# A change to a kernel

A Trainium2 kernel in Tile for eight cores. Each change is traced through the code before it is run; then its result is given, and at the end why.

## The inputs

From the reference program:

~~~python
D_MODEL = 1024
BATCH = 1
SEQ = 1024
DEPTH = 2
GRID_W = 64
CTX_LEN = 256
N_FOURIER_GROUPS = 4
FOURIER_GROUP_DIM = D_MODEL // 8
FOURIER_WIDTH = N_FOURIER_GROUPS * FOURIER_GROUP_DIM
N_SGU_HEADS = 4
SGU_HEAD_DIM = D_MODEL // 8
SGU_WIDTH = N_SGU_HEADS * SGU_HEAD_DIM
CHUNK = 128
EVEN_IN_WIDTH = FOURIER_WIDTH + 2 * SGU_WIDTH
EVEN_OUT_WIDTH = FOURIER_WIDTH + SGU_WIDTH
NA_HEADS = 16
NA_HEAD_DIM = D_MODEL // NA_HEADS
WIN_H = 8
WIN_W = 16
D_FF = 2816
CONV_W = 3
N_MOD = 6
EPS = 1e-6
NEG_INF = -1e30
N_EVEN = (DEPTH + 1) // 2
N_ODD = DEPTH // 2
kernel_name = "hybrid_fourier_sgu_natten_dit"
_drawn_inputs = setup_float32
def setup_float32(seed: int = 0) -> dict:
    key = jax.random.key(0)
    ks = jax.random.split(key, 24)
    nrm = jax.random.normal
    D = D_MODEL
    return {
        "x": nrm(ks[0], (BATCH, SEQ, D), jnp.float32),
        "c": nrm(ks[1], (BATCH, D), jnp.float32),
        "ctx": nrm(ks[2], (BATCH, CTX_LEN, D), jnp.float32),
        "c_ctx": nrm(ks[3], (D,), jnp.float32),
        "norm1_g": 1.0 + 0.1 * nrm(ks[4], (DEPTH, D), jnp.float32),
        "norm2_g": 1.0 + 0.1 * nrm(ks[5], (DEPTH, D), jnp.float32),
        "ada_w": 0.5 * D ** -0.5 * nrm(ks[6], (DEPTH, D, N_MOD * D), jnp.float32),
        "ada_b": 0.02 * nrm(ks[7], (DEPTH, N_MOD * D), jnp.float32),
        "even_w_in": D ** -0.5 * nrm(ks[8], (N_EVEN, D, EVEN_IN_WIDTH), jnp.float32),
        "even_w_s": CHUNK ** -0.5 * nrm(ks[9], (N_EVEN, N_SGU_HEADS, CHUNK, CHUNK), jnp.float32),
        "even_b_s": 1.0 + 0.1 * nrm(ks[10], (N_EVEN, N_SGU_HEADS, CHUNK), jnp.float32),
        "even_w_out": EVEN_OUT_WIDTH ** -0.5 * nrm(ks[11], (N_EVEN, EVEN_OUT_WIDTH, D), jnp.float32),
        "odd_w_qkv": D ** -0.5 * nrm(ks[12], (N_ODD, D, 3 * D), jnp.float32),
        "odd_q_g": 1.0 + 0.1 * nrm(ks[13], (N_ODD, NA_HEAD_DIM), jnp.float32),
        "odd_k_g": 1.0 + 0.1 * nrm(ks[14], (N_ODD, NA_HEAD_DIM), jnp.float32),
        "odd_rpb": 0.1 * nrm(ks[15], (N_ODD, NA_HEADS, 2 * WIN_H - 1, 2 * WIN_W - 1), jnp.float32),
        "odd_w_o": D ** -0.5 * nrm(ks[16], (N_ODD, D, D), jnp.float32),
        "ffn_w_up": D ** -0.5 * nrm(ks[17], (DEPTH, D, 2 * D_FF), jnp.float32),
        "ffn_conv_w": CONV_W ** -0.5 * nrm(ks[18], (DEPTH, CONV_W, D_FF), jnp.float32),
        "ffn_conv_b": 0.02 * nrm(ks[19], (DEPTH, D_FF), jnp.float32),
        "ffn_w_down": D_FF ** -0.5 * nrm(ks[20], (DEPTH, D_FF, D), jnp.float32),
    }
def setup_float32(seed=0):
    import zlib
    import numpy as np
    out = dict(_drawn_inputs(seed))
    spreads = {}
    factors = {'ctx': 2.769,
     'even_b_s': 3.456,
     'odd_q_g': 8.0,
     'odd_k_g': 8.0,
     'odd_rpb': 29.066,
     'ffn_conv_b': 8.0}
    for name, (base, spread) in spreads.items():
        noise = np.random.default_rng([zlib.crc32(name.encode()), seed]).standard_normal(out[name].shape)
        drawn = base * np.exp(spread * noise) if base else spread * noise
        out[name] = __import__('jax').numpy.asarray(drawn.astype(out[name].dtype))
    for name, factor in factors.items():
        out[name] = (out[name] * factor).astype(out[name].dtype)
    return out
def setup_inputs():
    return {k: jnp.asarray(v).astype(jnp.bfloat16) for k, v in setup_float32(0).items()}
~~~

## The kernel

This version passes the check below. Parts that the changes do not touch are left out, as marked.

~~~python
import math
from contextlib import ExitStack
import ml_dtypes
import numpy as np
import concourse.bass as bass
from concourse import mybir
from concourse.kernels.custom_comms.operand import DstId, remote_transfer
from concourse.libnrt import (
    PhysicalAddress,
    get_dma_mask_from_physical,
    logical_to_physical_core_id,
)
BF = mybir.dt.bfloat16
F32 = mybir.dt.float32
AF = mybir.ActivationFunctionType
ALU = mybir.AluOpType
AX = mybir.AxisListType
ALL = ("core_a", "core_b", "hbm")
PAIR = ("core_a", "core_b")
G8 = [list(range(8))]
EPS = 1e-6
NEG = -1e30
def input_shard_spec():
    return {
        "even_w_s": (None, PAIR, None, None),
        "even_b_s": (None, PAIR, None),
        "odd_rpb": (None, ALL, None, None),
        "ffn_conv_w": (None, None, "hbm"),
        "ffn_conv_b": (None, "hbm"),
        "ffn_w_down": (None, "hbm", None),
    }
OFFB = [0, 8, 24, 32]
ROW0 = [0, 4]
def host_tables():
# ... lines 35 to 46 left out
    ang = 2 * np.pi * (np.outer(l, l) % 256) / 256
    t["dftc"] = np.stack([np.cos(ang) / 16.0, -np.sin(ang) / 16.0], 1).reshape(2, 128, 512).astype(bf).copy()
    blk = np.zeros((128, 128), np.float32)
    blk[:64, :64] = 1
# ... lines 51 to 53 left out
    for B in range(4):
# ... lines 55 to 59 left out
    for r in range(8):
# ... lines 61 to 68 left out
        if r < 7:
            mk[r, :, 12 + r + 1] = 1
    t["masks"] = mk
    nm = np.full((8, 128, 12, 32), NEG, np.float32)
    for R in range(2):
        for B in range(4):
            for ri in range(8):
                for ci in range(16):
# ... lines 77 to 82 left out
                    nm[R * 4 + B, ci * 8 + ri][ok] = 0
    t["nmask"] = nm.reshape(8, 128, 384).transpose(1, 0, 2).astype(bf).copy()
    return t
def phys_of(arm, r):
    return logical_to_physical_core_id(arm.logical - arm.logical % 8 + r, arm.node_id_4 & 1, trn_type="TRN2")
def kernel(tc, ins, outs):
    nc = tc.nc
    T = {k: nc.inline_tensor(v, name="tbl_" + k) for k, v in host_tables().items()}
    with (
        tc.sbuf_pool(name="sb", bufs=1) as sb,
        tc.sbuf_pool(name="wk", bufs=2) as wk,
        tc.psum_pool(name="ps", bufs=1) as pp,
        tc.tile_pool(name="dr", bufs=1, space=bass.MemoryType.DRAM) as dr,
    ):
        with tc.manual_schedule(engines={mybir.EngineType.Activation}):
            body(tc, nc, ins, outs, T, sb, wk, pp, dr)
def body(tc, nc, ins, outs, T, sb, wk, pp, dr):
    def big(name):
        return pp.tile([128, 1024], F32, name=name, tag="big", bufs=3)
    def sm(name, dt=F32):
        return pp.tile([128, 512 if dt == F32 else 1024], dt, name=name, tag="sm", bufs=2)
    cur = [None]
    def tl(shape, dt, name, **kw):
        return cur[0].tile(shape, dt, name=name, **kw)
    def tp(shape, dt, name, **kw):
        return sb.tile(shape, dt, name=name, **kw)
    def after(inst, gate, sync=True):
        if gate is not None:
            c = mybir.DependencyClass.Sync if sync else mybir.DependencyClass.NoSync
            tc.add_manual_dep(inst.ins, gate.ins.name, mybir.DependencyInfo(c, mybir.DependencyReason.DATA), reason="order of loads")
        return inst
    mm = nc.tensor.matmul
    pid = nc.sync.partition_id()
# ... lines 116 to 123 left out
    s1a = ExitStack()
    cur[0] = s1a.enter_context(tc.sbuf_pool(name="s1a", bufs=1))
    rFl = tl([128, 8, 130], BF, "rFl")
    rFc = tl([128, 8, 34], BF, "rFc")
# ... lines 128 to 142 left out
    def load_ada(i, gate=None):
        src = ins["ada_w"][i].rearrange("(k p) n -> p k n", p=128)
        ts = tp([128, 8, 256], BF, f"adas{i}", tag="adas")
        tr = tp([128, 8, 512], BF, f"adar{i}", tag="adar")
        def do_s():
            after(nc.sync.dma_start(out=ts[:], in_=src[:, :, bass.ds(pid * 256, 256)]), gate)
        def do_r():
            for h in range(2):
                after(nc.sync.dma_start(out=tr[:, 4 * h:4 * h + 4, :], in_=src[:, 4 * h:4 * h + 4, bass.ds(pid * 512 + 2048, 512)]), gate)
        return (ts, tr), do_s, do_r
    adaw = [None, None]
    adaw[0], do_s, do_r = load_ada(0)
# ... lines 155 to 159 left out
    zp = tl([30, 128], BF, "zp")
    nc.gpsimd.memset(zp[:], 0.0)
    nc.sync.dma_start(out=zp[:, 48:79], in_=ins["odd_rpb"][0].rearrange("h d c -> (h d) c"))
    win = tl([128, 8, 3, 128], BF, "win")
# ... lines 164 to 173 left out
    z2 = tl([128, 736], BF, "z2")
    nc.gpsimd.memset(z2[:], 0.0)
    scr1 = dr.tile([30, 128], BF, name="scr1")
    nc.sync.dma_start(out=scr1[:], in_=zp[:])
    scr2 = dr.tile([128, 736], BF, name="scr2")
    nc.sync.dma_start(out=scr2[:], in_=z2[:])
    s2 = scr2[:]
# ... lines 181 to 185 left out
    bsb = tl([128, 128], BF, "bsb")
    nc.sync.dma_start(out=bsb[:], in_=ins["even_b_s"][0][0:1, :].to_broadcast([128, 128]))
    masks = tp([128, 24], F32, "masks")
    nc.sync.dma_start(out=masks[:], in_=T["masks"][bass.ds(pid, 1), :, :].rearrange("a p n -> (a p) n"))
    def load_sq(name, src, ks, t=None, gate=None):
        if t is None:
            t = tp([128, 8, 1024], BF, name, tag="wsq")
        s = src.rearrange("(k p) n -> p k n", p=128)
        for k in ks:
            after(nc.sync.dma_start(out=t[:, k:k + 2, :], in_=s[:, k:k + 2, :]), gate)
        return t
    wout = load_sq("wout", ins["even_w_out"][0], (4, 6))
    xo = tl([128, 1024], BF, "xo")
# ... lines 199 to 207 left out
        for B in range(4):
# ... lines 209 to 218 left out
    def wup_tile(i, j0):
        pool, tag, bufs = (sb, "wupa", 2) if j0 < 4 else (wupb[0], "wupb", 4)
        return pool.tile([128, 8, 2, 256], BF, name=f"wup{i}_{j0}", tag=tag, bufs=bufs)
    def load_up(i, j0, gate=None):
        s = ins["ffn_w_up"][i].rearrange("(k p) n -> p k n", p=128)
        n = min(2, 11 - j0) * 128
        t = wup_tile(i, j0)
        for gv in range(2):
            after(nc.sync.dma_start(out=t[:, :, gv, 0:n], in_=s[:, :, bass.ds(par * 1408 + gv * 2816 + j0 * 128, n)]), gate)
        return t
    def load_dn(i, gate=None):
        dn = tp([128, 11, 1024], BF, f"wdn{i}", tag="wdn")
        s = ins["ffn_w_down"][i].rearrange("(j p) n -> p j n", p=128)
        for j0, j1 in ((0, 3), (3, 6), (6, 9), (9, 11)):
            after(nc.sync.dma_start(out=dn[:, j0:j1, :], in_=s[:, j0:j1, :]), gate)
        return dn
    ones = tp([128, 128], BF, "ones")
    nc.gpsimd.memset(ones[:], 1.0)
    epst = tp([128, 1], F32, "epst")
    nc.gpsimd.memset(epst[:], EPS)
    vec0 = tp([128, 144], F32, "vec0")
    vec1 = tp([128, 72], F32, "vec1")
# ... lines 241 to 252 left out
    def pair_send(sem, dst, src):
        for arm in tc.SwitchCoreId([mybir.EngineType.Pool], n=128):
            me = arm.logical % 8
            ps, pd = phys_of(arm, me), phys_of(arm, me ^ 1)
            pa = PhysicalAddress.from_phys(pd)
            cc.remote_dma_fused([
                remote_transfer(
                    dst_ids=[DstId(rid=pa.rid, pnc=pa.pnc)],
                    dma_engine_mask=get_dma_mask_from_physical(ps, pd),
                    remote_sem=sem.sem, src=src, dst=dst,
                )
            ])
    def exch(dst, src):
        sem = sems.pop()
        pair_send(sem, dst, src)
        cc.wait_inc(sem, 16, acquire=[dst])
    def bcast(dst, src):
        sem = sems.pop()
        inc = cc.remote_dma_broadcast_einops(dst, src, remote_sem=sem, repeat="R p f -> S p R f")
        return cc.wait_inc(sem, inc, acquire=[dst])
    def a2a(dst, src):
        sem = sems.pop()
        inc = cc.remote_dma_broadcast_einops(dst[:], src[:], remote_sem=sem, rearrange="R p S f -> S p R f")
        return cc.wait_inc(sem, inc, acquire=[dst[:]])
    mods = [tp([128, 2, 48], F32, f"mod{i}") for i in range(2)]
    As = [[tp([128, 2, 8], F32, f"A{i}_{n}") for n in range(2)] for i in range(2)]
    def ada_mm(i, part, mloc, o):
        nm, base = (2, 0) if part == 0 else (4, 2)
        p = sm(f"pada{i}{part}")
        for m in range(nm):
            for k in range(8):
                mm(p[:, 2 * m:2 * m + 2], lhsT=adaw[i][part][:, k, m * 128:(m + 1) * 128], rhs=svec[:, k, :], start=(k == 0), stop=(k == 7))
        nc.vector.tensor_copy(mloc[:, o:o + nm, :], p[:, 0:2 * nm].rearrange("p (m v) -> p m v", v=2))
    def ada_put(i, part, e):
        nm, base = (2, 0) if part == 0 else (4, 16)
        b = vec0[:, 48 + 48 * i + base:48 + 48 * i + base + 8 * nm].rearrange("p (r m) -> p r m", r=8)
        for v in range(2):
            o = mods[i][:, v, base:base + 8 * nm].rearrange("p (r m) -> p r m", r=8)
            nc.vector.tensor_tensor(o, e.rearrange("p r (m v) -> p r m v", v=2)[:, :, :, v], b, op=ALU.add)
    def ada_A(i, n):
        a = As[i][n]
        sc = mods[i][:, :, 8 + 24 * n:16 + 24 * n]
        g = vec0[:, 16 + 16 * n + 8 * i:24 + 16 * n + 8 * i]
        nc.vector.tensor_scalar(a[:], sc, 1.0, None, op0=ALU.add)
        return nc.vector.tensor_tensor(a[:], a[:], g.unsqueeze(1).to_broadcast([128, 2, 8]), op=ALU.mult)
    def sh(i, n, v):
        return mods[i][:, v, 24 * n:24 * n + 8]
    def gate(i, n, v):
        return mods[i][:, v, 16 + 24 * n:24 + 24 * n]
    mls = tl([128, 2, 2], F32, "mls")
    ada_mm(0, 0, mls, 0)
# ... lines 304 to 309 left out
    def rows_norm(i):
        nc.scalar.activation(rst[:, i:i + 1], ss[:, i:i + 1], AF.Ln, bias=epst[:], scale=1.0 / 1024)
        nc.scalar.activation(rst[:, i:i + 1], rst[:, i:i + 1], AF.Exp, scale=-0.5)
        nc.vector.tensor_scalar(xn[:, i, :], xhf[:, i, :], rst[:, i:i + 1], None, op0=ALU.mult)
    for i in range(5):
        junk = wk.tile([128, 1024], BF, name="junk", tag="qrr")
# ... lines 316 to 320 left out
    for k in range(8):
# ... lines 322 to 324 left out
        for a, b, v, on_act in ((0, 512, 0, k % 2), (512, 640, 1, 1 - k % 2)):
            if on_act:
                nc.scalar.activation(hT[:, k, a:b], p[:, a:b], AF.Identity, scale=A0[0][:, v, k:k + 1], bias=sh(0, 0, v)[:, k:k + 1])
            else:
                nc.vector.tensor_scalar(hT[:, k, a:b], p[:, a:b], A0[0][:, v, k:k + 1], sh(0, 0, v)[:, k:k + 1], op0=ALU.mult, op1=ALU.add)
    pf = big("pf")
    for k in range(8):
        for a, b in ((0, 512), (512, 640)):
            mm(pf[:, a:b], lhsT=win[:, k, 0, :], rhs=hT[:, k, a:b], start=(k == 0), stop=(k == 7))
    fT = tl([128, 640], BF, "fT", tag="fT")
    nc.vector.tensor_copy(fT[:], pf[:, 0:640])
    pv = big("pv")
    for i in range(5):
        for k in range(8):
            mm(pv[:, i * 128:(i + 1) * 128], lhsT=hT[:, k, i * 128:(i + 1) * 128], rhs=win[:, k, 2, :], start=(k == 0), stop=(k == 7))
    pu = big("pu")
    for a, b in ((0, 512), (512, 640)):
        for k in range(8):
# ... lines 343 to 350 left out
    vss = tl([128, 5], F32, "vss")
    nc.vector.tensor_reduce(vss[:], vsq[:], axis=AX.X, op=ALU.add)
    nc.scalar.activation(vss[:], vss[:], AF.Ln, bias=epst[:], scale=1.0 / 128)
    vr = tl([128, 5], F32, "vr")
    nc.scalar.activation(vr[:], vss[:], AF.Exp, scale=-0.5)
    vc = tl([128, 5, 128], BF, "vc")
    nc.vector.tensor_tensor(vc[:], vg[:], vr[:].unsqueeze(2).to_broadcast([128, 5, 128]), op=ALU.mult)
    fcs = tl([128, 5, 256], BF, "fcs")
    for i0 in (0, 2, 4):
# ... lines 360 to 367 left out
    nc.vector.tensor_copy(wsT[:], p[:, 0:128])
    pF = big("pF")
    for q in range(2):
        for i in range(4):
# ... lines 372 to 375 left out
    for i in range(4):
        mm(pFc[:, 256:257], lhsT=fcs[:, i, 0:128], rhs=alt[:], start=(i == 0), stop=(i == 3))
    pS = big("pS")
    for i in range(5):
        mm(pS[:, i * 128:(i + 1) * 128], lhsT=vc[:, i, :], rhs=wsT[:], start=True, stop=True)
# ... lines 381 to 384 left out
    for t in (Gl, Gc, Fl, Fc):
        nc.gpsimd.memset(t[:], 0.0)
    S_ = tl([128, 512], F32, "S_")
    nc.scalar.copy(S_[:], pF[:, 512:1024])
    nc.vector.tensor_tensor(Fl[:, 0:4, 1:129], pF[:, 0:512].rearrange("p (s w) -> p s w", w=128), S_[:].rearrange("p (s w) -> p s w", w=128), op=ALU.add)
    def rev(t, start, dims):
        a = t[:, 0:512]
        return bass.AP(a.tensor, a.offset + start, [list(a.ap[0])] + dims)
    nc.vector.tensor_tensor(Fl[:, 4, 2:129], rev(pF, 511, [[-1, 127]]), rev(S_, 511, [[-1, 127]]), op=ALU.subtract)
    nc.vector.tensor_tensor(Fl[:, 5:8, 1:129], rev(pF, 384, [[-128, 3], [-1, 128]]), rev(S_, 384, [[-128, 3], [-1, 128]]), op=ALU.subtract)
    nc.scalar.copy(Fl[:, 4, 1:2], pFc[:, 256:257])
    nc.scalar.copy(Fc[:, :, 1:33], pFc[:, 0:256].rearrange("p (s w) -> p s w", w=32))
    for t, w in ((Fl, 128), (Fc, 32)):
        nc.gpsimd.tensor_copy(t[:, 1:8, 0:1], t[:, 0:7, w:w + 1])
        nc.gpsimd.tensor_copy(t[:, 0:7, w + 1:w + 2], t[:, 1:8, 1:2])
    a2a(rFl, Fl)
    a2a(rFc, Fc)
    sg = tl([128, 5, 128], F32, "sg", tag="vsq")
    nc.vector.tensor_tensor(sg[:], pS[:, 0:640].rearrange("p (a b) -> p a b", b=128), bsb[:].unsqueeze(1).to_broadcast([128, 5, 128]), op=ALU.add)
    gg = tl([128, 640], BF, "gg", tag="fT")
    nc.vector.tensor_tensor(gg[:], sg[:].rearrange("p a b -> p (a b)"), uT[:], op=ALU.mult)
    for t, w, base in ((Gl, 128, 0), (Gc, 32, 512)):
        n = 4 * w
        for hf in range(2):
            src = gg[:, base:base + n]
            m = masks[:, hf:hf + 1]
            s4 = src.rearrange("p (s w) -> p s w", w=w)
            nc.vector.tensor_scalar(t[:, 4 * hf:4 * hf + 4, 1:w + 1], s4, m, None, op0=ALU.mult)
            if hf == 0:
                nc.vector.tensor_scalar(t[:, 1:5, 0:1], s4[:, :, w - 1:w], m, None, op0=ALU.mult)
                nc.vector.tensor_scalar(t[:, 0:3, w + 1:w + 2], s4[:, 1:4, 0:1], m, None, op0=ALU.mult)
            else:
                nc.vector.tensor_scalar(t[:, 5:8, 0:1], s4[:, 0:3, w - 1:w], m, None, op0=ALU.mult)
                nc.vector.tensor_scalar(t[:, 3:7, w + 1:w + 2], s4[:, :, 0:1], m, None, op0=ALU.mult)
# ... lines 419 to 433 left out
    for k in range(8):
        nc.tensor.transpose(p[:, k * 128:(k + 1) * 128], xo[:, k * 128:(k + 1) * 128], ident[:])
    nc.scalar.copy(xT[:, :, 1:129], p[:].rearrange("p (k n) -> p k n", n=128))
    p = sm("pxc", BF)
    for k in range(8):
        nc.tensor.transpose(p[:, k * 34:(k + 1) * 34], xc[:, k * 128:(k + 1) * 128], ident[0:34, 0:34])
        nc.tensor.transpose(p[:, 512 + k * 2:512 + (k + 1) * 2], xh[:, k * 128:(k + 1) * 128], ident[0:2, 0:2])
    nc.scalar.copy(xT[:, :, 130:164], p[:, 0:272].rearrange("p (k n) -> p k n", n=34))
    hv = p[:, 512:528].rearrange("p (k n) -> p k n", n=2)
    nc.scalar.copy(xT[:, :, 0:1], hv[:, :, 0:1])
    nc.scalar.copy(xT[:, :, 129:130], hv[:, :, 1:2])
    aT = tl([128, 8, 164], BF, "aT")
    for o, (rl, rc) in ((4, (rGl, rGc)), (0, (rFl, rFc))):
        vl = rl[:].rearrange("p (g e) f -> p g e f", e=2)
        vcx = rc[:].rearrange("p (g e) f -> p g e f", e=2)
        nc.vector.tensor_tensor(aT[:, o:o + 4, 0:130], vl[:, :, 0, :], vl[:, :, 1, :], op=ALU.add)
        aT_done = nc.vector.tensor_tensor(aT[:, o:o + 4, 130:164], vcx[:, :, 0, :], vcx[:, :, 1, :], op=ALU.add)
    def fm_stats(sq, W, nm, outs_, col=False):
        p = sm("pst" + nm)
        for k in range(8):
            mm(p[:, 0:W], lhsT=ones[:], rhs=sq[:, k, :], start=(k == 0), stop=(k == 7))
        if col:
            for k in range(8):
                mm(p[:, W:W + 1], lhsT=sq[:, k, 0:128], rhs=ones[:, 0:1], start=(k == 0), stop=(k == 7))
            W += 1
        lv = wk.tile([128, 164], F32, name="lv", tag="lv", bufs=1)
        nc.scalar.activation(lv[:, 0:W], p[:, 0:W], AF.Ln, bias=epst[:], scale=1.0 / 1024)
        for dst, a, b in outs_:
            nc.scalar.activation(dst, lv[:, a:b], AF.Exp, scale=-0.5)
    def halo_fix(dst, nsh, k0, k1, cols):
        for c, mc, v in cols:
            nc.vector.scalar_tensor_tensor(dst[:, k0:k1, c], dst[:, k0:k1, c], masks[:, mc:mc + 1], nsh[:, v, mc - 2, k0:k1], op0=ALU.mult, op1=ALU.add)
    def make_nsh(i, nm):
        nsh = tp([128, 2, 2, 8], F32, nm)
        for v in range(2):
            for e in range(2):
                nc.gpsimd.tensor_scalar(nsh[:, v, e, :], sh(i, 1, v), masks[:, 20 + e:21 + e], -1.0, op0=ALU.mult, op1=ALU.mult)
        return nsh
    def proj_res(i, w, a, W, segs, x, h, hp, rv, nsh, cols, nm):
        nv = len(segs)
        sq = tl([128, 8, W], BF, "sq" + nm, tag="sq")
        for v in range(nv):
            nc.gpsimd.tensor_copy(h[:, :, W + v], sh(i, 1, v))
        for m0 in range(0, 8, 2):
            p = big("py" + nm)
            for m in (m0, m0 + 1):
                c = (m - m0) * 512
                for k in (4, 5, 6, 7, 0, 1, 2, 3):
                    mm(p[:, c:c + W], lhsT=w[:, k, m * 128:(m + 1) * 128], rhs=a[:, k, :], start=(k == 4), stop=(k == 3))
            for m in (m0, m0 + 1):
                c = (m - m0) * 512
                for s0, s1, v, _ in segs:
                    nc.vector.scalar_tensor_tensor(x[:, m, s0:s1], p[:, c + s0:c + s1], gate(i, 0, v)[:, m:m + 1], x[:, m, s0:s1], op0=ALU.mult, op1=ALU.add)
                    nc.scalar.activation(h[:, m, s0:s1], x[:, m, s0:s1], AF.Identity, scale=As[i][1][:, v, m:m + 1])
                nc.gpsimd.tensor_tensor(sq[:, m, :], x[:, m, :], x[:, m, :], op=ALU.mult)
            if m0 in (2, 6):
                halo_fix(h, nsh, m0 - 2, m0 + 2, cols)
                f = lambda t: t[:, m0 - 2:m0 + 2, :].rearrange("p a b -> p (a b)")
                exch(f(hp), f(h))
        fm_stats(sq, W, nm, [(rv[:, 0, :], 0, W)])
        for c, mc, v in cols:
            nc.vector.tensor_scalar(rv[:, 0, c:c + 1], rv[:, 0, c:c + 1], masks[:, mc:mc + 1], masks[:, mc + 18:mc + 19], op0=ALU.mult, op1=ALU.add)
        exch(rv[:, 1, :], rv[:, 0, :])
    seg0 = [(0, 130, 0, 0), (130, 164, 1, 130)]
# ... lines 498 to 509 left out
    wb = ExitStack()
    wupb[0] = wb.enter_context(tc.sbuf_pool(name="wupb", bufs=1, reuse_waits="tile"))
    s2a = wb.enter_context(tc.sbuf_pool(name="s2a", bufs=1, reuse_waits="tile"))
    hall = [s2a.tile([128, 8, 2, 160], BF, name=f"hall{i}", tag=f"hall{i}") for i in range(4)]
    rvall = s2a.tile([128, 8, 161], F32, name="rvall")
    xbr = s2a.tile([128, 8, 16], F32, name="xbr")
    rO = s2a.tile([128, 8, 130], BF, name="rO")
    hpar1 = s2a.tile([128, 8, 131], BF, name="hpar1")
    rv1 = s2a.tile([128, 2, 130], F32, name="rv1")
    rs1 = s2a.tile([128, 1024], BF, name="rs1")
    PC = [(0, 512), (512, 768), (768, 1024)]
    obuf = [dr.tile([8, 128, b - a], BF, name=f"obuf{a}") for a, b in PC]
    shared = [e0[1], rs0] + hall + [rvall, xbr, rO, hpar1, rv1, rs1] + obuf
    cur[0] = s1b.enter_context(tc.sbuf_pool(name="s1b", bufs=1, reuse_waits="tile"))
    def ffn_up(i, W, segs, hown, hpar, rv, wup, act, hook):
        nv = len(segs)
        WW = W + nv
        P = {}
        w3 = tp([128, 11], F32, f"w3_{i}")
        nc.vector.tensor_tensor(w3[:], vec2[:, 33 * i:33 * i + 11], vec2[:, 33 * i + 11:33 * i + 22], op=ALU.add)
        nc.vector.tensor_tensor(w3[:], w3[:], vec2[:, 33 * i + 22:33 * i + 33], op=ALU.add)
        def part(j, b):
            h = (hown, hpar)[b]
            p = P[j]
            for gv in range(2):
                o = gv * 512 + b * WW
                for k in range(8):
                    last = mm(p[:, o:o + WW], lhsT=wup[j // 2][:, k, gv, (j % 2) * 128:(j % 2) * 128 + 128], rhs=h[:, k, :], start=(k == 0), stop=(k == 7))
            return last
        pend = []
        def evac(j):
# ... lines 541 to 545 left out
            bb = wk.tile([128, 4], F32, name="bb", bufs=3)
            nc.vector.tensor_scalar(bb[:, 0:nv], p[:, W:WW], w3[:, j:j + 1], cb, op0=ALU.mult, op1=ALU.add)
            nc.vector.tensor_copy(bb[:, 2:2 + nv], p[:, 512 + W:512 + WW])
            T_ = wk.tile([128, 2, W], F32, name="Tt", tag="wA", bufs=3)
            nc.vector.tensor_tensor(T_[:], gp[:, :, 0:W], rv[:], op=ALU.mult)
            t = wk.tile([128, 2, W - 2], F32, name="ct", tag="qrr")
            nc.scalar.mul(t[:], T_[:, :, 0:W - 2], w_[0])
            U = wk.tile([128, 2, W - 2], BF, name="Ut", tag="wC")
            nc.vector.tensor_tensor(U[:], vp[:, :, 1:W - 1], rv[:, :, 1:W - 1], op=ALU.mult)
            nc.vector.scalar_tensor_tensor(t[:], T_[:, :, 1:W - 1], w_[1], t[:], op0=ALU.mult, op1=ALU.add)
            nc.vector.scalar_tensor_tensor(t[:], T_[:, :, 2:W], w_[2], t[:], op0=ALU.mult, op1=ALU.add)
            if pend:
                fin(*pend.pop())
            pend.append((j, t, U, bb))
        def fin(j, t, U, bb):
            s = wk.tile([128, 2, W - 2], BF, name="st", tag="wD")
            for a, b, v in segs:
                nc.scalar.activation(s[:, :, a:b], t[:, :, a:b], AF.Silu, bias=bb[:, v:v + 1])
                nc.vector.scalar_tensor_tensor(act[:, j, :, a:b], U[:, :, a:b], bb[:, 2 + v:3 + v], s[:, :, a:b], op0=ALU.add, op1=ALU.mult)
        def second(j):
            last = part(j, 1)
            hook(j, last)
            evac(j)
        for j in range(11):
            P[j] = big(f"pup{i}")
            part(j, 0)
            if j == 2:
# ... lines 573 to 581 left out
    def build_bias(gate_):
        after(nc.sync.dma_start(out=nmask[:], in_=T["nmask"][:, :, :]), gate_)
        for h in range(2):
            for R in range(2):
                for B in range(4):
                    base = s2.offset + (h * 4 + B) * 16 * 736 + (11 - 4 * R) * 32
                    src = bass.AP(s2.tensor, base, [[736, 16], [-32, 8], [1, 384]])
                    after(nc.sync.dma_start(out=bias[:, h, R * 4 + B, :], in_=src), gate_)
    def add_mask(h):
        for t in range(0, 8, 4):
            nc.vector.tensor_tensor(bias[:, h, t:t + 4, :], bias[:, h, t:t + 4, :], nmask[:, t:t + 4, :], op=ALU.add)
    wqkv = tp([128, 8, 3, 128], BF, "wqkv")
    blk = tp([128, 128], BF, "blk")
# ... lines 595 to 626 left out
    for v in range(2):
        nc.gpsimd.tensor_copy(sh1[:, :, v], sh(1, 0, v))
        nc.gpsimd.tensor_copy(shb[:, :, v, :], sh(1, 0, v).unsqueeze(2).to_broadcast([128, 8, 128]))
    pb = sm("pb")
    for i in range(2):
# ... lines 632 to 637 left out
    nc.vector.tensor_copy(bqk[:], pb[:, 0:4])
    bvt = tp([128, 2, 128], F32, "bvt")
    nc.vector.tensor_copy(bvt[:], pb[:, 128:384].rearrange("p (v d) -> p v d", v=2))
    nc.scalar.preload_act_table_set("natural_log_exp_and_others")
    ps0 = tl([128, 8, 162], BF, "ps0")
    seg1 = [(0, 130, 0, 0), (130, 162, 1, 130)]
    x2 = tp([128, 8, 162], F32, "x2", tag="adar")
    hqt = tp([128, 8, 160], BF, "hq", tag="hpar0")
    hq = [hqt[:, 2 * i:2 * i + 2, :] for i in range(4)]
    sq = tl([128, 8, 162], BF, "sqb", tag="sq")
    A1 = As[1]
    def dn_send(m0):
        f = lambda t: t[:, m0:m0 + 2, :].rearrange("p a b -> p (a b)")
        exch(f(rs0), f(ps0))
    def dn_recv(m0):
        for m in (m0, m0 + 1):
            for s0, s1, v, _ in seg1:
                nc.vector.scalar_tensor_tensor(x2[:, m, s0:s1], rs0[:, m, s0:s1], gate(0, 1, v)[:, m:m + 1], x1[:, m, s0 + 1:s1 + 1], op0=ALU.mult, op1=ALU.add)
            for a, b, v, oa in ((0, 128, 0, 0), (130, 162, 1, 128)):
                nc.scalar.activation(hq[m // 2][:, m % 2, oa:oa + b - a], x2[:, m, a:b], AF.Identity, scale=A1[0][:, v, m:m + 1])
            nc.gpsimd.tensor_tensor(sq[:, m, :], x2[:, m, :], x2[:, m, :], op=ALU.mult)
        i = m0 // 2
        bcast(hall[i][:].rearrange("p r a b -> p r (a b)"), hq[i].rearrange("p a b -> p (a b)"))
    for m0 in range(0, 8, 2):
        p = big("pdn0")
        for m in (m0, m0 + 1):
            c = (m - m0) * 512
            for j in range(11):
                mm(p[:, c:c + 324], lhsT=wdn0[:, j, m * 128:(m + 1) * 128], rhs=act0[:, j].rearrange("p b w -> p (b w)"), start=(j == 0), stop=(j == 10))
        for m in (m0, m0 + 1):
            c = (m - m0) * 512
            nc.scalar.copy(ps0[:, m, :], p[:, c + 162:c + 324])
            for s0, s1, v, _ in seg1:
                nc.vector.scalar_tensor_tensor(x1[:, m, s0 + 1:s1 + 1], p[:, c + s0:c + s1], gate(0, 1, v)[:, m:m + 1], x1[:, m, s0 + 1:s1 + 1], op0=ALU.mult, op1=ALU.add)
        dn_send(m0)
        if m0:
            dn_recv(m0 - 2)
    dn_recv(6)
    rvq = tp([128, 161], F32, "rvq")
    ordered = ExitStack()
    ordered.enter_context(tc.manual_schedule(engines={mybir.EngineType.PE, mybir.EngineType.DVE}))
    pk, pkc, pq = big("pk"), sm("pkc"), big("pq")
    def qk_mm(k):
        hh = hall[k // 2][:, :, k % 2, :]
        st, sp = (k == 0), (k == 7)
        for a in range(2):
            mm(pk[:, a * 512:(a + 1) * 512], lhsT=wqkv[:, k, 1, :], rhs=hh[:, 4 * a:4 * a + 4, 0:128], start=st, stop=sp)
        mm(pkc[:, 0:256], lhsT=wqkv[:, k, 1, :], rhs=hh[:, :, 128:160], start=st, stop=sp)
        for a in range(2):
            mm(pq[:, a * 512:(a + 1) * 512], lhsT=wqkv[:, k, 0, :], rhs=hh[:, 4 * a:4 * a + 4, 0:128], start=st, stop=sp)
    for k in range(4):
        qk_mm(k)
    fm_stats(sq, 162, "b", [(rvq[:, 0:128], 0, 128), (rvq[:, 128:161], 130, 163)], col=True)
    bcast(rvall[:], rvq[:])
    xb = tp([128, 8, 2], F32, "xb")
    nc.vector.tensor_copy(xb[:, :, 0:1], x2[:, :, 0:1])
    nc.vector.tensor_copy(xb[:, :, 1:2], x2[:, :, 127:128])
    bcast(xbr[:], xb[:].rearrange("p k e -> p (k e)"))
    for k in range(4, 8):
        qk_mm(k)
    s1b.close()
    s2_ = ExitStack()
    cur[0] = s2_.enter_context(tc.sbuf_pool(name="s2", bufs=1, reuse_waits="tile"))
    qk = tl([128, 2304], BF, "qk", tag="qk")
    qh = qk[:, 0:1024].rearrange("p (a b c r) -> p a b c r", a=2, b=4, c=16)
    kh = qk[:, 1024:2304]
    hctx = tl([128, 4, 2, 256], BF, "hctx", tag="hctx")
    for i in range(4):
        nc.gpsimd.tensor_copy(hctx[:, i].rearrange("p a (r c) -> p a r c", r=8), hall[i][:, :, :, 128:160].rearrange("p r a c -> p a r c"))
    vctx = tl([128, 2, 128], BF, "vctx")
    pvv = big("pvv")
    def v_mm(*Rs):
        for R in Rs:
            for k in range(8):
                mm(pvv[:, R * 128:(R + 1) * 128], lhsT=hall[k // 2][:, R, k % 2, 0:128], rhs=wqkv[:, k, 2, :], start=(k == 0), stop=(k == 7))
    Vw = [tl([128, 4, 128], BF, f"Vw{B}") for B in range(4)]
    def v_win(B):
        p = sm("pvw")
        for e in range(2):
            mm(p[:, 0:512], lhsT=sel[:, B, e, :], rhs=vsb[:].rearrange("p (i e) d -> p e i d", e=2)[:, e], start=(e == 0), stop=(e == 1))
        nc.scalar.copy(Vw[B][:].rearrange("p i d -> p (i d)"), p[:, 0:512])
    gq, gk = vec1[:, 70:71], vec1[:, 71:72]
    gqk = tl([128, 1], F32, "gqk")
    nc.vector.scalar_tensor_tensor(gqk[:], gq, 0.125, gk, op0=ALU.mult, op1=ALU.mult)
    rl = lambda a: rvall[:, 4 * a:4 * a + 4, 0:128]
    segs = [(pkc, 0, 256, bqk[:, 3:4], 1024, rvall[:, :, 128:160]), (pk, 0, 512, bqk[:, 2:3], 0, rl(0)), (pk, 512, 512, bqk[:, 2:3], 512, rl(1)),
            (pq, 0, 512, bqk[:, 0:1], None, rl(0)), (pq, 512, 512, bqk[:, 0:1], None, rl(1))]
    Q = {}
    def sA(i):
        ps, a, n, b_, o, rvv = segs[i]
        kr = wk.tile([128, 512], F32, name="kr", tag="wA", bufs=3)
        r_ = rvv.shape[1]
        nc.vector.tensor_tensor(kr[:, 0:n].rearrange("p (r c) -> p r c", r=r_), ps[:, a:a + n].rearrange("p (r c) -> p r c", r=r_), rvv, op=ALU.mult)
        sq_ = wk.tile([128, 512], BF, name="qsq", tag="wC")
        nc.scalar.activation(sq_[:, 0:n], kr[:, 0:n], AF.Square, bias=b_)
        Q[i] = [kr, sq_, None]
    def sB(i):
        n = segs[i][2]
        p = sm("pqs")
        mm(p[:, 0:n], lhsT=blk[:], rhs=Q[i][1][:, 0:n], start=True, stop=True)
        rr = wk.tile([128, 512], F32, name="qrr")
        nc.scalar.activation(rr[:, 0:n], p[:, 0:n], AF.Ln, bias=epst[:], scale=1.0 / 64)
        nc.scalar.activation(rr[:, 0:n], rr[:, 0:n], AF.Exp, scale=-0.5)
        Q[i][2] = rr
    def sC(i):
        ps, a, n, b_, o, _ = segs[i]
        kr, _, rr = Q[i]
        if o is not None:
            nc.vector.scalar_tensor_tensor(kh[:, o:o + n], kr[:, 0:n], b_, rr[:, 0:n], op0=ALU.add, op1=ALU.mult)
        else:
            R = a // 512
            eng = nc.gpsimd if R else nc.vector
            eng.tensor_scalar(kr[:], kr[:], b_, gqk[:], op0=ALU.add, op1=ALU.mult)
            v4 = lambda x: x.rearrange("p (r b c) -> p r b c", b=4, c=16)
            for B in range(4):
                eng.tensor_tensor(qh[:, R, B].rearrange("p c r -> p r c"), v4(kr[:])[:, :, B, :], v4(rr[:])[:, :, B, :], op=ALU.mult)
    onef = tl([1, 1], F32, "onef")
    nc.gpsimd.memset(onef[:], 1.0)
    rvc = tl([1, 256], F32, "rvc", tag="oT")
    nc.gpsimd.tensor_copy(rvc[:].rearrange("p (r c) -> p r c", r=8), rvall[0:1, :, 128:160])
    rcol = tl([128, 2], F32, "rcol")
    v_mm(0, 1)
    sA(0)
    sA(1)
    v_mm(2)
    sB(0)
    sA(2)
    v_mm(3)
    prc = sm("prc")
    for a in range(2):
        mm(prc[:, a:1 + a], lhsT=rvc[0:1, a * 128:(a + 1) * 128], rhs=onef[:], start=True, stop=True)
    sB(1)
    sC(0)
    sA(3)
    v_mm(4)
    sB(2)
    sC(1)
    v_mm(5)
    sA(4)
    sC(2)
    sB(3)
    v_mm(6, 7)
    vsb = tl([128, 8, 128], BF, "vsb", tag="oT")
    for R in range(8):
        nc.vector.scalar_tensor_tensor(vsb[:, R, :], pvv[:, R * 128:(R + 1) * 128], rvall[:, R, 160:161], bvt[:, 0, :], op0=ALU.mult, op1=ALU.add)
    sC(3)
    sB(4)
    pvc = sm("pvc")
    for a in range(2):
        for k in range(8):
            mm(pvc[:, a * 128:(a + 1) * 128], lhsT=hctx[:, k // 2, k % 2, a * 128:(a + 1) * 128], rhs=wqkv[:, k, 2, :], start=(k == 0), stop=(k == 7))
    nc.vector.tensor_copy(rcol[:], prc[:, 0:2])
    for e in range(2):
        nc.vector.scalar_tensor_tensor(vctx[:, e, :], pvc[:, e * 128:(e + 1) * 128], rcol[:, e:e + 1], bvt[:, 1, :], op0=ALU.mult, op1=ALU.add)
    sC(4)
    k4 = kh[:, 0:1024].rearrange("p (r c) -> p r c", c=64)
    units = [(R, B, h) for R in range(2) for B in range(4) for h in range(2)]
    NU = len(units)
    SP, PE_, PT, DEN, NM, OS = {}, {}, {}, {}, {}, {}
    first = []
    sbuf2 = [big("psc0"), big("psc1")]
    pvo = big("pvo")
    pob = pvo[:, 512:576].bitcast(BF)
    def a_scores(u):
        if u >= NU:
            return
        R, B, h = units[u]
        h0, h1 = 64 * h, 64 * h + 64
        q_ = qh[h0:h1, R, B].rearrange("p c r -> p (c r)")
        p = SP[u] = sbuf2[u % 2]
        mm(p[:, 128:512], lhsT=ident[:], rhs=bias[:, h, R * 4 + B, :], start=True, stop=False)
        mm(p[:, 128:512], lhsT=q_, rhs=k4[h0:h1, ROW0[R]:ROW0[R] + 12, OFFB[B]:OFFB[B] + 32], start=False, stop=True)
        mm(p[:, 512:768], lhsT=q_, rhs=kh[h0:h1, 1024:1280], start=True, stop=True)
    def a_max(u):
        if u >= NU:
            return
        NM[u] = wk.tile([128, 1], F32, name="nm", bufs=3)
        nc.vector.tensor_reduce(NM[u][:], SP[u][:, 128:768], axis=AX.X, op=ALU.max, negate=True)
    def a_exp(u):
        if u >= NU:
            return
        if u % 2 == 0:
            DEN[u // 2] = wk.tile([128, 2], F32, name="den", bufs=3)
        PE_[u] = wk.tile([128, 640], BF, name="pe_", tag="wD")
        nc.scalar.activation(PE_[u][:], SP[u][:, 128:768], AF.Exp, bias=NM[u][:], accum_out=DEN[u // 2][:, u % 2:u % 2 + 1])
    def a_trans(u):
        if u >= NU:
            return
        pt = sm("pt", BF)
        for t in range(5):
            nc.tensor.transpose(pt[:, t * 128:(t + 1) * 128], PE_[u][:, t * 128:(t + 1) * 128], ident[:])
        PT[u] = wk.tile([128, 5, 128], BF, name="pT", bufs=3)
        nc.vector.tensor_copy(PT[u][:, 0:2, :].rearrange("p a b -> p (a b)"), pt[:, 0:256])
        PT[u, 1] = pt
    def a_copy(u):
        if u < NU:
            nc.scalar.copy(PT[u][:, 2:5, :].rearrange("p a b -> p (a b)"), PT[u, 1][:, 256:640])
    def a_pv(j):
        R, B, _ = units[2 * j]
        for h in range(2):
            h0, h1 = 64 * h, 64 * h + 64
            for t in range(5):
                rhs = Vw[B][:, R + t, h0:h1] if t < 3 else vctx[:, t - 3, h0:h1]
                i_ = mm(pvo[:, h0:h1], lhsT=PT[2 * j + h][:, t, :], rhs=rhs, start=(t == 0), stop=(t == 4))
        first.append(i_)
    def a_osb(j):
        nc.vector.reciprocal(DEN[j][:], DEN[j][:])
        OS[j] = wk.tile([128, 128], BF, name="osb")
        nc.vector.tensor_tensor(OS[j][:].rearrange("p (h d) -> p h d", h=2), pvo[:, 0:128].rearrange("p (h d) -> p h d", h=2), DEN[j][:].unsqueeze(2).to_broadcast([128, 2, 64]), op=ALU.mult)
    def a_po(j):
        nc.tensor.transpose(pob[:, 0:128], OS[j][:], ident[:])
        return pob
    def a_oT(j, po):
        R, B, _ = units[2 * j]
        nc.vector.tensor_copy(
            oT[:, 4 * R:4 * R + 4, 1:129].rearrange("p s (e b c) -> p s e b c", e=2, b=4)[:, :, :, B, :],
            po[:, 0:128].rearrange("p (c s e) -> p s e c", s=4, e=2),
        )
    a_scores(0)
    a_max(0)
    a_scores(1)
    a_max(1)
    a_exp(0)
    for B in range(4):
        v_win(B)
    oT = tl([128, 8, 130], BF, "oT", tag="oT")
    nc.gpsimd.memset(oT[:], 0.0)
    for i in range(NU + 1):
        a_scores(i + 2)
        if i < NU:
            a_exp(i + 1)
        a_max(i + 2)
        if i < NU:
            a_trans(i)
            a_copy(i)
        if i % 2 == 1 and i > 2:
            j = (i - 3) // 2
            po = a_po(j)
            a_oT(j, po)
        if i % 2 == 0 and i >= 2:
            a_pv(i // 2 - 1)
            a_osb(i // 2 - 1)
    po = a_po(NU // 2 - 1)
    a_oT(NU // 2 - 1, po)
    ordered.close()
    S = {"first": first[0]}
    g_ = S["first"]
    wo = load_sq("wo", ins["odd_w_o"][0], (4, 6, 0, 2), gate=g_)
    for j0 in (4, 6, 8):
        wup1.append(load_up(1, j0, g_))
    nc.vector.tensor_copy(oT[:, 1:8, 0:1], oT[:, 0:7, 128:129])
    nc.vector.tensor_copy(oT[:, 0:7, 129:130], oT[:, 1:8, 1:2])
    a2a(rO, oT)
    x3 = tp([128, 8, 130], F32, "x3", tag="adas")
    nc.gpsimd.tensor_copy(x3[:, :, 1:129], x2[:, :, 0:128])
    xv = xbr[:].rearrange("p r (k e) -> p k r e", e=2)
    for e, col, m0 in ((1, 0, 4), (0, 129, 12)):
        t = wk.tile([128, 8, 8], F32, name="hx")
        nc.gpsimd.tensor_tensor(t[:], xv[:, :, :, e], masks[:, m0:m0 + 8].unsqueeze(1).to_broadcast([128, 8, 8]), op=ALU.mult)
        nc.vector.tensor_reduce(x3[:, :, col], t[:], axis=AX.X, op=ALU.add)
    seg3 = [(0, 130, 0, 0)]
    hown1 = tp([128, 8, 131], BF, "hown1", tag="hown")
    proj_res(1, wo, rO, 130, seg3, x3, hown1, hpar1, rv1, make_nsh(1, "nsh1"), [(0, 2, 0), (129, 3, 0)], "c")
    nc.scalar.preload_act_table_set("silu_and_others")
    act1 = tp([128, 11, 2, 128], BF, "act1", tag="xT")
    def hook1(j, last):
        if j == 0:
            wup1.append(load_up(1, 10, last))
            st0["wdn1"] = load_dn(1, last)
    ffn_up(1, 130, [(0, 128, 0)], hown1, hpar1, rv1, wup1, act1, hook1)
    gx = tp([128, 2, 1024], F32, "gx", tag="adar")
    g2b, xr = gx[:, 0], gx[:, 1]
    for k0 in (0, 4):
        p = sm("pg2")
        for k in range(k0, k0 + 4):
            dg = wk.tile([128, 128], BF, name="dg")
            nc.gpsimd.tensor_scalar(dg[:], ident[:], gate(1, 1, 0)[:, k:k + 1], None, op0=ALU.mult)
            mm(p[:, (k - k0) * 128:(k - k0 + 1) * 128], lhsT=ones[:], rhs=dg[:], start=True, stop=True)
        nc.scalar.copy(g2b[:, k0 * 128:(k0 + 4) * 128], p[:, 0:512])
    xhi = s2a.tile([128, 8, 128], BF, name="xhi", tag="hall0")
    xlo = s2a.tile([128, 8, 128], BF, name="xlo", tag="hall1")
    nc.gpsimd.tensor_copy(xhi[:], x3[:, :, 1:129])
    nc.gpsimd.tensor_tensor(xlo[:], x3[:, :, 1:129], xhi[:], op=ALU.subtract)
    for k0 in (0, 4):
        p = sm("pxr")
        for k in range(k0, k0 + 4):
            c = (k - k0) * 128
            mm(p[:, c:c + 128], lhsT=xhi[:, k, :], rhs=ident[:], start=True, stop=False)
            mm(p[:, c:c + 128], lhsT=xlo[:, k, :], rhs=ident[:], start=False, stop=True)
        nc.scalar.copy(xr[:, k0 * 128:(k0 + 4) * 128], p[:, 0:512])
    ps1 = s2a.tile([128, 1024], BF, name="ps1", tag="hall2")
    z1 = tl([128, 1024], F32, "z1", tag="qk")
    orow = s2a.tile([128, 1024], BF, name="orow", tag="hall3")
    for i, (a, b) in enumerate(PC):
        p = big("pdn1")
        n = b - a
        for e in (1, 0):
            for j in range(11):
                mm(p[:, e * 512:e * 512 + n], lhsT=act1[:, j, e, :], rhs=st0["wdn1"][:, j, a:b], start=(j == 0), stop=(j == 10))
            if e == 1:
                nc.vector.tensor_tensor(ps1[:, a:b], p[:, 512:512 + n], g2b[:, a:b], op=ALU.mult)
                exch(rs1[:, a:b], ps1[:, a:b])
            else:
                nc.vector.tensor_tensor(z1[:, a:b], p[:, 0:n], g2b[:, a:b], op=ALU.mult)
                nc.vector.tensor_tensor(z1[:, a:b], z1[:, a:b], xr[:, a:b], op=ALU.add)
        nc.vector.tensor_tensor(orow[:, a:b], z1[:, a:b], rs1[:, a:b], op=ALU.add)
        sem = sems.pop()
        inc = cc.remote_dma_broadcast_einops(obuf[i][:].rearrange("r p f -> (r p) f"), orow[:, a:b], remote_sem=sem, repeat="R p f -> S (R p) f")
# ... lines 946 to 951 left out
~~~

## The check

Each version is built for the chip and then run in the instruction-level simulator with its race detector on. The run must end, and the outputs must be finite and agree with the reference within bounds. A version can fail by a data race, a semaphore race, a deadlock, NaN or inf, wrong values, a read of memory that it has not written, or a refusal by the build. The simulator fills memory that was never written with NaN and refuses most reads of bytes that still belong to an earlier tile. Tile gives a tile its slot at its first write; tiles of one tag take their slots in the order in which the code first writes them, while other ready work may be reordered; a deadlock over slots is found when the kernel is built.

## Change 1, to the kernel above

~~~diff
--- before.py
+++ after.py
@@ -768,6 +768,7 @@
         mm(prc[:, a:1 + a], lhsT=rvc[0:1, a * 128:(a + 1) * 128], rhs=onef[:], start=True, stop=True)
     sB(1)
     sC(0)
+    nc.vector.tensor_copy(rcol[:], prc[:, 0:2])
     sA(3)
     v_mm(4)
     sB(2)
@@ -778,26 +779,20 @@
     sB(3)
     v_mm(6, 7)
     vsb = tl([128, 8, 128], BF, "vsb", tag="oT")
-    for R in range(8):
-        nc.vector.scalar_tensor_tensor(vsb[:, R, :], pvv[:, R * 128:(R + 1) * 128], rvall[:, R, 160:161], bvt[:, 0, :], op0=ALU.mult, op1=ALU.add)
-    sC(3)
-    sB(4)
     pvc = sm("pvc")
     for a in range(2):
         for k in range(8):
             mm(pvc[:, a * 128:(a + 1) * 128], lhsT=hctx[:, k // 2, k % 2, a * 128:(a + 1) * 128], rhs=wqkv[:, k, 2, :], start=(k == 0), stop=(k == 7))
-    nc.vector.tensor_copy(rcol[:], prc[:, 0:2])
-    for e in range(2):
-        nc.vector.scalar_tensor_tensor(vctx[:, e, :], pvc[:, e * 128:(e + 1) * 128], rcol[:, e:e + 1], bvt[:, 1, :], op0=ALU.mult, op1=ALU.add)
-    sC(4)
+    sC(3)
+    def v_row(*Rs):
+        for R in Rs:
+            nc.vector.scalar_tensor_tensor(vsb[:, R, :], pvv[:, R * 128:(R + 1) * 128], rvall[:, R, 160:161], bvt[:, 0, :], op0=ALU.mult, op1=ALU.add)
     k4 = kh[:, 0:1024].rearrange("p (r c) -> p r c", c=64)
     units = [(R, B, h) for R in range(2) for B in range(4) for h in range(2)]
     NU = len(units)
     SP, PE_, PT, DEN, NM, OS = {}, {}, {}, {}, {}, {}
     first = []
     sbuf2 = [big("psc0"), big("psc1")]
-    pvo = big("pvo")
-    pob = pvo[:, 512:576].bitcast(BF)
     def a_scores(u):
         if u >= NU:
             return
@@ -826,19 +821,19 @@
         pt = sm("pt", BF)
         for t in range(5):
             nc.tensor.transpose(pt[:, t * 128:(t + 1) * 128], PE_[u][:, t * 128:(t + 1) * 128], ident[:])
-        PT[u] = wk.tile([128, 5, 128], BF, name="pT", bufs=3)
-        nc.vector.tensor_copy(PT[u][:, 0:2, :].rearrange("p a b -> p (a b)"), pt[:, 0:256])
+        PT[u] = [wk.tile([128, 2, 128], BF, name="pTa", bufs=3), wk.tile([128, 3, 128], BF, name="pTb", bufs=3)]
+        nc.vector.tensor_copy(PT[u][0][:].rearrange("p a b -> p (a b)"), pt[:, 0:256])
         PT[u, 1] = pt
     def a_copy(u):
         if u < NU:
-            nc.scalar.copy(PT[u][:, 2:5, :].rearrange("p a b -> p (a b)"), PT[u, 1][:, 256:640])
+            nc.scalar.copy(PT[u][1][:].rearrange("p a b -> p (a b)"), PT[u, 1][:, 256:640])
     def a_pv(j):
         R, B, _ = units[2 * j]
         for h in range(2):
             h0, h1 = 64 * h, 64 * h + 64
             for t in range(5):
                 rhs = Vw[B][:, R + t, h0:h1] if t < 3 else vctx[:, t - 3, h0:h1]
-                i_ = mm(pvo[:, h0:h1], lhsT=PT[2 * j + h][:, t, :], rhs=rhs, start=(t == 0), stop=(t == 4))
+                i_ = mm(pvo[:, h0:h1], lhsT=PT[2 * j + h][t // 2 > 0][:, t % 2 if t < 2 else t - 2, :], rhs=rhs, start=(t == 0), stop=(t == 4))
         first.append(i_)
     def a_osb(j):
         nc.vector.reciprocal(DEN[j][:], DEN[j][:])
@@ -854,15 +849,36 @@
             po[:, 0:128].rearrange("p (c s e) -> p s e c", s=4, e=2),
         )
     a_scores(0)
+    v_row(0, 1, 2, 3)
     a_max(0)
+    a_exp(0)
+    for e in range(2):
+        nc.vector.scalar_tensor_tensor(vctx[:, e, :], pvc[:, e * 128:(e + 1) * 128], rcol[:, e:e + 1], bvt[:, 1, :], op0=ALU.mult, op1=ALU.add)
+    sB(4)
+    v_row(4, 5, 6, 7)
+    v_win(0)
     a_scores(1)
     a_max(1)
-    a_exp(0)
-    for B in range(4):
-        v_win(B)
+    v_win(1)
+    v_win(2)
+    v_win(3)
+    sC(4)
+    pvo = big("pvo")
+    pob = pvo[:, 512:576].bitcast(BF)
     oT = tl([128, 8, 130], BF, "oT", tag="oT")
     nc.gpsimd.memset(oT[:], 0.0)
+    def residual_halo():
+        x3 = tp([128, 8, 130], F32, "x3", tag="adas")
+        nc.gpsimd.tensor_copy(x3[:, :, 1:129], x2[:, :, 0:128])
+        xv = xbr[:].rearrange("p r (k e) -> p k r e", e=2)
+        for e, col, m0 in ((1, 0, 4), (0, 129, 12)):
+            t = wk.tile([128, 8, 8], F32, name="hx")
+            nc.gpsimd.tensor_tensor(t[:], xv[:, :, :, e], masks[:, m0:m0 + 8].unsqueeze(1).to_broadcast([128, 8, 8]), op=ALU.mult)
+            nc.vector.tensor_reduce(x3[:, :, col], t[:], axis=AX.X, op=ALU.add)
+        return x3
     for i in range(NU + 1):
+        if i == 9:
+            x3 = residual_halo()
         a_scores(i + 2)
         if i < NU:
             a_exp(i + 1)
@@ -888,13 +904,6 @@
     nc.vector.tensor_copy(oT[:, 1:8, 0:1], oT[:, 0:7, 128:129])
     nc.vector.tensor_copy(oT[:, 0:7, 129:130], oT[:, 1:8, 1:2])
     a2a(rO, oT)
-    x3 = tp([128, 8, 130], F32, "x3", tag="adas")
-    nc.gpsimd.tensor_copy(x3[:, :, 1:129], x2[:, :, 0:128])
-    xv = xbr[:].rearrange("p r (k e) -> p k r e", e=2)
-    for e, col, m0 in ((1, 0, 4), (0, 129, 12)):
-        t = wk.tile([128, 8, 8], F32, name="hx")
-        nc.gpsimd.tensor_tensor(t[:], xv[:, :, :, e], masks[:, m0:m0 + 8].unsqueeze(1).to_broadcast([128, 8, 8]), op=ALU.mult)
-        nc.vector.tensor_reduce(x3[:, :, col], t[:], axis=AX.X, op=ALU.add)
     seg3 = [(0, 130, 0, 0)]
     hown1 = tp([128, 8, 131], BF, "hown1", tag="hown")
     proj_res(1, wo, rO, 130, seg3, x3, hown1, hpar1, rv1, make_nsh(1, "nsh1"), [(0, 2, 0), (129, 3, 0)], "c")
~~~

### Trace

1. Hunks in order.
- 768: `tensor_copy(rcol[:], prc[:, 0:2])` moves up, after `sC(0)`.
- 778: the vsb loop becomes `v_row`; pvc (tag "sm") is filled before `sC(3)`; `sB(4)`, the vctx writes and `sC(4)` leave; `pvo = big("pvo")` leaves.
- 826: PT[u] becomes pTa [128,2,128] and pTb [128,3,128], 3 bufs each; `a_pv` indexes the pair.
- 854: a new prologue interleaves `v_row`, vctx, `sB(4)`, `v_win`, `sC(4)`; pvo is made after it; `residual_halo` is defined and called at i == 9.
- 888: the x3/hx block (tags "adas", "hx") leaves its old place.

2. rcol. Both writes of prc, columns 0 and 1, stand before `sB(1)`. The copy follows `sC(0)`, so it reads two written columns. rcol's readers are the vctx lines, later on the same ordered DVE. Tile adds the waits for PE to DVE and for the DVE read-after-write. prc's slot is now released before `sA(3)`.

3. Tag "sm", 2 slots of one bank. First writes on PE: pkc, pstb, pqs0, prc, pqs1, pqs2, pqs3, pvc, pqs4, pvw0 to pvw3, then pt. pqs0 and prc take the slots of pkc (last read `sA(0)`) and pstb (last read ACT Ln). pqs1 can take pqs0's slot after its Ln. pqs2, pqs3 and pvc each find a slot whose reader is an earlier Ln or the rcol copy. At pqs4 pvc still holds a slot until vctx; the other is pqs3's, freed by Ln of `sB(3)`, ahead of `a_exp(0)` on ACT. pvw0 takes pvc's or pqs4's slot. Could vctx wait for PE work behind pvw0? vctx stands on DVE behind `v_row(0, 1, 2, 3)` and `a_max(0)`, which need only v_mm and `a_scores(0)`, both earlier on PE. No cycle there.

4. Tag "big", 3 slots of two banks: pk, pq, pvv, then psc0, psc1, pvo. psc0's first write is in `a_scores(0)`; pk was last read by `sA(2)`, and pq by `sA(4)`, both earlier on DVE. psc1 takes the other in `a_scores(1)`. pvo's first write is `a_pv(0)` at i = 2; pvv's last reader is `v_row(4, 5, 6, 7)`, already on DVE before `v_win(0)` can run. The closures `a_pv`, `a_osb` and `a_po` name pvo and pob, which are bound before the loop calls any of them.

5. Does `a_scores(0)` read a qh or kh not yet written? It reads qh[R=0] from `sC(3)`, kh 0:1024 from `sC(1)` and `sC(2)`, and kh 1024:1280 from `sC(0)`. All four are above it. R = 1 comes from `sC(4)` on gpsimd, now after `v_win(3)`. units[8] is the first with R = 1, and `a_scores(8)` is called at i = 6, after `sC(4)` in trace order, so a read-after-write dependency covers it. Its inputs kr (tag wA, third of 3 bufs at most in use) and rr4 are SBUF, legal for GpSimd.

6. rr4 comes from `sB(4)`: PE order is pvc, `a_scores(0)`, pqs4, `v_win(0)`, `a_scores(1)`, `v_win(1..3)`. ACT order is Exp of `sB(3)`, `a_exp(0)`, Ln and Exp of `sB(4)`, four pvw copies, `a_exp(1)`. `a_exp(0)` needs NM[0] from `a_max(0)`, which needs only psc0. Each ACT head waits for PE or DVE items that precede it in the trace, and steps 3 and 4 find no slot wait on later work, so PE, DVE and ACT likely close no ring.

7. `v_win(0)` contracts `vsb[:].rearrange("p (i e) d -> p e i d", e=2)[:, e]` for e = 0 and 1: all eight rows. `v_row(0, 1, 2, 3)` and `v_row(4, 5, 6, 7)` both precede it, so no row is unwritten.

8. Tag "oT", one slot in s2: rvc, vsb, oT. rvc's last reader is the prc matmul, long before `v_row(0...)`. vsb's last reader is `v_win(3)`. The oT memset on Pool comes behind `sC(4)` in the text; if it were placed first it would wait for `v_win(3)` on PE, which does not need `sC(4)`. `a_scores(8)`, the first to need `sC(4)`, is far later. No ring through Pool either.

9. vctx reads `pvc[:, e * 128:(e + 1) * 128]`; both column groups are complete before `a_scores(0)`. The second group's start clears bits of the whole bank, as the Trainium skill's PSUM page says of `first_mm`, but group a = 0 has finished by then and only its bits go, not its data. vctx is first read in `a_pv(0)` for t = 3, 4.

10. PT index `[t // 2 > 0]`: t = 0 gives pTa 0, t = 1 pTa 1, t = 2 pTb 0, t = 3 pTb 1, t = 4 pTb 2. The widths are 256 and 384, matching pt[:, 0:256] and pt[:, 256:640]. Live copies at i = 2: PT[0], PT[1] and the new PT[2], then `a_pv(0)` reads the first two; at i = 3 `a_trans(3)` takes the released slot of PT[0]. At i = 16 no new PT is made and `a_pv(7)` reads PT[14], PT[15]. Three bufs serve. Bytes per partition: 3 * (512 + 768) = 3840, equal to 3 * 1280.

11. Do DVE and ACT now read pt's bank at the same moment? The PSUM page says reads against reads collide in one bank and quadrant. Both copies read the same tile pt, and Tile serializes same-bank accesses of two engines within a tensor. That rests on the source tile, which has not been split.

12. `residual_halo` at i == 9, between loop trips. x3 takes tag "adas", formerly the layer's first ada slice; sh(1, 0) and As[1][0] already fed earlier work, so the matmuls on that slice are behind. No printed "adas" tile is first written between i = 9 and the old place. x2 is complete after `dn_recv(6)`, and xbr after `bcast(xbr[:], ...)` with its acquire, before s2 opens.

13. DVE now meets two `tensor_reduce` on hx mid-loop. They wait for Pool multiplies whose inputs are xbr and masks; Pool owes nothing there to a later DVE item. A peer's xb is sent before its own attention, so no cross-core ring forms. x3's columns 0 and 129 come from the reduces and 1:129 from the copy: all 130 are written before `proj_res`. The outer `x3 = residual_halo()` binds the name used there. Removing the old block drops no wait: the xbr acquire sits in `bcast`.

14. Weighing. No unwritten read, slot ring, illegal operand or index error is found. The riskiest new access is `v_win(0)` on vsb while its rows are split over two calls, closed by `v_row(4, 5, 6, 7)` above `v_win(0)`; next is the earlier first write of x3 in "adas". The lines left out could hold another user of that tag, but none printed does. The forecast is a pass.

Verdict before the run: it passes the check (chance of passing: 88 in 100).

### Result

The version passed the check.

## Why change 1 passed

A near version deadlocked:

~~~text
concourse.bass_interp.DeadlockException: Deadlock detected!
Tile dg_4301 (needed by I-4302, InstTensorScalarPtr from kernel.py::923) is waiting for a slot of tag 'dg' (without tag= or offset=, a tile's tag is its name) of pool 'wk' (bufs=2); all of that tag's slots are held by dg_4295, dg_4298.
Tile oT_2839 (needed by I-2840, InstMemset from kernel.py::869) is waiting for a slot of tag 'oT' (without tag= or offset=, a tile's tag is its name) of pool 's2' (bufs=1); all of that tag's slots are held by vsb_2763.
Tile pqs_2800 (needed by I-2801, InstMatmult from kernel.py::737) is waiting for a slot of tag 'sm' of pool 'ps' (bufs=2); all of that tag's slots are held by prc_2702, pvc_2764.
[cut]
~~~

From that version to this one:

~~~diff
--- before.py
+++ after.py
@@ -769,4 +769,5 @@
     sB(1)
     sC(0)
+    nc.vector.tensor_copy(rcol[:], prc[:, 0:2])
     sA(3)
     v_mm(4)
@@ -852,4 +853,6 @@
     a_max(0)
     a_exp(0)
+    for e in range(2):
+        nc.vector.scalar_tensor_tensor(vctx[:, e, :], pvc[:, e * 128:(e + 1) * 128], rcol[:, e:e + 1], bvt[:, 1, :], op0=ALU.mult, op1=ALU.add)
     sB(4)
     v_row(4, 5, 6, 7)
@@ -858,7 +861,4 @@
     a_max(1)
     v_win(1)
-    nc.vector.tensor_copy(rcol[:], prc[:, 0:2])
-    for e in range(2):
-        nc.vector.scalar_tensor_tensor(vctx[:, e, :], pvc[:, e * 128:(e + 1) * 128], rcol[:, e:e + 1], bvt[:, 1, :], op0=ALU.mult, op1=ALU.add)
     v_win(2)
     v_win(3)
~~~

The easiest place to break was PSUM tag "sm" (`bufs=2`). The original ran `sB(4)` before `pvc = sm("pvc")`. Now pvc comes first, so if prc is still unread when `sB(4)` needs its bank, prc and pvc hold both slots.

The near version shows this. Its message says pqs_2800 waits for a slot of 'sm' held by prc_2702 and pvc_2764; line 737, counted back from the hunk at line 768, is the matmul in `sB`, and `sB(4)` is its only call after pvc. There the rcol copy, which frees prc, and the vctx reads, which free pvc, stood after `a_max(1)` on ordered DVE. `a_max(1)` needs `a_scores(1)`, which stands behind `sB(4)` on ordered PE, so the ring closes. The oT wait for vsb (read by the later `v_win`) and the dg wait are likely downstream.

Here `nc.vector.tensor_copy(rcol[:], prc[:, 0:2])` follows `sC(0)`, before pvc is written, and the vctx lines stand ahead of `sB(4)`, with `a_max(0)` the last DVE work before them, so they wait for no PE work after `a_scores(0)`. The early copy alone would likely do, since pqs3's or prc's slot is then free; not run. That prc and pvc held both slots is shown by the message; that a slot comes free only after its tile's last reader is how Tile releases a tile, and the order comes from the code.

On a chip. No chip run of this version is shown, and a pass in the simulator leaves that open.

The trace in hindsight. The forecast was right. Step 3 decided it: it lists pvc before pqs4, lets prc go at the rcol copy, and finds vctx on DVE behind `v_row(0, 1, 2, 3)` and `a_max(0)`, which need nothing on PE after `a_scores(0)`. Step 2 supplies the copy's new place. Step 14 names `v_win(0)` on vsb as riskiest; the near version's failure shows the "sm" slots before pqs4 were the tighter place. Step 12 leans on lines left out, for other users of "adas" and for the layer-1 ada matmuls; the pass settles that, as it does the Pool order in steps 8 and 13, for the simulator. Recounted: 3 * (512 + 768) = 3840 bytes per partition, `a_scores(8)` at i = 6, `a_pv(7)` at i = 16.

To carry over. When a change moves a PSUM tile's first write ahead of another tile of the same two-slot tag on manually ordered engines, list the slot holders at each first write, and check that at least one holder's last reader is not queued behind work that needs that write.
